# A change to a kernel

A Trainium2 kernel in raw Bass. Each change is traced through the code before it is run; then its result is given, and at the end why.

## The inputs

From the reference program:

~~~python
D_MODEL = 1024
BATCH = 1
SEQ = 512
DEPTH = 1
N_META = 16
GRID_W = 64
Q_BLOCK = 128
ROPE_THETA = 10000.0
MLA_HEADS = 4
Q_LORA = 256
KV_LORA = 128
NOPE_DIM = 128
ROPE_DIM = 64
V_DIM = 128
QK_DIM = NOPE_DIM + ROPE_DIM
GQA_HEADS = 4
GQA_KV_HEADS = 2
GQA_DIM = 128
AXIAL_HALF = GQA_DIM // 2
MLA_WIDTH = MLA_HEADS * V_DIM
GQA_WIDTH = GQA_HEADS * GQA_DIM
MIX_WIDTH = MLA_WIDTH + GQA_WIDTH
IN_SPLITS = (Q_LORA, KV_LORA, ROPE_DIM, GQA_HEADS * GQA_DIM, GQA_KV_HEADS * GQA_DIM, GQA_KV_HEADS * GQA_DIM)
IN_COLS = sum(IN_SPLITS)
IN_OFFSETS = tuple(int(o) for o in np.cumsum(IN_SPLITS)[:-1])
N_EXPERTS = 32
TOP_K = 4
D_FF = D_MODEL
SWIGLU_LIMIT = 7.0
SWIGLU_ALPHA = 1.702
RMS_EPS = 1e-6
LN_EPS = 1e-5
DEEPNORM_ALPHA = (2.0 * DEPTH) ** 0.25
DEEPNORM_BETA = (8.0 * DEPTH) ** -0.25
CHUNK = 64
N_PREV_CHUNKS = 8
BAND = (N_PREV_CHUNKS + 1) * CHUNK
HEAD_DIM = 64
H_A = 8
H_B = 4
V_DIM_B = 2 * HEAD_DIM
W_A = H_A * HEAD_DIM
QK_B = H_B * 2 * HEAD_DIM
REL_CLIP = 128
def setup_inputs(seed=0):
    out = dict(first_inputs(seed))
    for name, value in second_inputs(seed + 1).items():
        if name != "x":
            out[name + "_2"] = value
    return out
def setup_inputs(seed=0):
    import zlib
    import numpy as np
    out = dict(_drawn_inputs(seed))
    spreads = {}
    factors = {'b_router': 3.862,
     'b_gate_up': 8.0,
     'b_down': 5.836,
     'b_gate_2': 6.491,
     'rel_bias_2': 3.876,
     'lambda_q1_2': 8.0,
     'lambda_k1_2': 8.0,
     'lambda_q2_2': 64.0,
     'lambda_k2_2': 51.616,
     'subln_g_2': 5.459,
     'ln1_b_2': 2.712,
     'ln2_b_2': 2.797}
    for name, (base, spread) in spreads.items():
        noise = np.random.default_rng([zlib.crc32(name.encode()), seed]).standard_normal(out[name].shape)
        drawn = base * np.exp(spread * noise) if base else spread * noise
        out[name] = __import__('jax').numpy.asarray(drawn.astype(out[name].dtype))
    for name, factor in factors.items():
        out[name] = (out[name] * factor).astype(out[name].dtype)
    return out
~~~

## The kernel

This version passes the check below. Parts that the changes do not touch are left out, as marked.

~~~python
import math
from contextlib import ExitStack
import concourse.bass as bass
from concourse import mybir
F32 = mybir.dt.float32
I32 = mybir.dt.int32
U32 = mybir.dt.uint32
F32R = mybir.dt.float32r
ALU = mybir.AluOpType
ACT = mybir.ActivationFunctionType
AX = mybir.AxisListType
P = 128
D = 1024
KD = D // P
S = 512
NT = S // P
META = 16
L = S + META
LH = L // 2
QLORA, KVLORA, ROPE, NOPE, VDIM = 256, 128, 64, 128, 128
HM = 4
HG, HKV = 4, 2
# ... lines 23 to 25 left out
E, TOPK = 32, 4
T = 128
EMBED_ORDER = (4, 0, 1, 2, 3)
XTRA = (S * TOPK - E) // T
ITEMS = E + XTRA
# ... lines 31 to 37 stand in the diff
SW = 4096
NW, NH = 3, 2
PIECES = 4
SPLIT_A = ((4, 0), (5, 6), (6, 11))
SPLIT_B = ((7, 0), (8, 8))
# ... lines 43 to 45 left out
DH = 64
# ... lines 47 to 52 left out
CHAINS = {
    "turned_psum": [("hT_psum", 9), ("oT_psum", 8), ("h1T_psum", 8), ("x2T_psum", 8), ("o2T_psum", 8),
# ... lines 55 to 67 left out
    "copied_act": [("z_raw", 14), ("vg_raw", 5), ("qr_raw", 4), ("qn_out", 4), ("v_out", 5), ("va2_out", 4),
                   ("qa2_out", 4), ("ka2_out", 4), ("qb2_out", 4), ("kb2_out", 4), ("vb2_out", 4)],
# ... lines 70 to 74 left out
    "ln_out": [("ln0_out", 5)] + [(f"ln{n}_out", 4) for n in (1, 2, 3)] + [("ln4_out", 8)],
    "ln_gb": [(f"ln{n}_gb", 32) for n in range(5)],
    "misc_act": [("sines", 2), ("gate_exp", 4), ("lam_exp", 1), ("gT_out", 1)],
    "partner_dve": [("rope_sin", 14), ("rope2_sin", 8)],
# ... lines 79 to 87 left out
    "rope_pool": [("rope_done", 14), ("rope2_done", 8)],
}
for _t in range(4):
    CHAINS[f"tile{_t}_moved"] = [(f"x{_t}_in", 16), (f"h1_{_t}_out", 16),
                                 (f"x2_{_t}_out", 16), (f"x2_{_t}_back", 16)]
# ... lines 93 to 101 left out
def build(nc, A, out):
    ctx = ExitStack()
    with ctx:
# ... lines 105 to 115 left out
        PS = ctx.enter_context(nc.psum_tensor("PS", [P, 8, 512], F32))
        ring_at = -(-nc.sbuf_base // 32) * 32
        ring = sb("ring", [P, 2 * CS * BW])
# ... lines 119 to 136 left out
        ident, permG, permB, triu, ones = (cm[:, i, :] for i in range(5))
        EPS_LN, EPS_1, EPS_2, INV, SGN = (colc[:, i:i + 1] for i in range(5))
        TOKID1, PAD1, PMOD = colc[:, 6:10], colc[:, 10:11], colc[:, 11:12]
        def v(at, *shape, parts=P, of=act):
            n = 1
            for x in shape:
                n *= x
            a = of[0:parts, at:at + n]
            if len(shape) == 2:
                a = a.rearrange("p (a b) -> p a b", a=shape[0])
            if len(shape) == 3:
                a = a.rearrange("p (a b c) -> p a b c", a=shape[0], b=shape[1])
            return a
        def part(at, *shape, parts=P):
            return v(at, *shape, parts=parts, of=act_parts)
        HN = v(0, 5, D)
        HT = v(5120, KD, L)
        qnT = v(5120, HM, S)
        knT = v(7168, HM, L)
        qaT = v(9344, 2, S)
        kvaT = v(10368, L)
        kpe, kpe_all = v(10896, L, parts=ROPE), v(10896, L)
        qgT = v(11424, HG, S)
        kgT = v(13472, HKV, L)
        V = v(14528, 5, HM * VDIM)
        Vg = v(17088, 5, HKV * VDIM)
        qrT, qrT_all = v(18368, HM, S, parts=ROPE), v(18368, HM, S)
        Pb = v(20416, 2, L)
        PTb = v(21472, 2, 5 * P)
        sqb = v(20416, 2, 1024)
        cosM, sinM = v(22752, L, parts=ROPE), v(23280, L, parts=ROPE)
        cosG, sinG = v(23808, L), v(24336, L)
        rb = v(24864, 2, L)
# ... lines 170 to 175 stand in the diff
        wqb = ring[:, 20480:22016].rearrange("p (k c) -> p k c", k=2)
        wkvb = ring[:, 22016:23040]
        w_o_s = ring[:, 12288:20480].rearrange("p (k c) -> p k c", k=KD)
        w_o_lo = ring_parts[:, 12288:20480].rearrange("p (k c) -> p k c", k=KD)
        w_o_hi = [part(at, D) for at in (5120, 6144, 7168, 8192, 14528, 15552, 18368, 19392)]
        H1 = ring[:, 20480:24576].rearrange("p (t d) -> p t d", t=NT)
# ... lines 182 to 233 left out
        W1 = [ring[:, c * BW:(c + 1) * BW] for c in range(CH)]
        W1lo = [nc.alloc_sbuf_tensor_at(f"low{c}", [P, BW], F32R, offset=ring_at + 4 * BW * c)[:, :] for c in range(CH)]
        W1hi = [part(12288 + c * BW, BW) for c in range(CS)]
        XN = v(0, NT, D)
        qa2, ka2 = v(8192, 4, S), v(10240, 4, S)
        va2 = v(12288, NT, S)
        qb2, kb2 = v(14336, 4, S), v(16384, 4, S)
        vb2 = v(18432, NT, S)
        e1b = v(20480, 2, S)
        e2b = v(21504, 2, S)
        pt2 = v(22528, 2, S)
# ... lines 245 to 251 stand in the diff
        W2 = [ring[:, i * SW:(i + 1) * SW] for i in range(NW)]
        W2lo = [ring_parts[:, i * SW:(i + 1) * SW] for i in range(NW)]
        W2hi = [ring_parts[:, (NW + i) * SW:(NW + i + 1) * SW] for i in range(NH)]
        X2hi = part(4096, KD, S)
# ... lines 256 to 270 left out
        def slot_used(n):
            kind, c = plan_block2()[n]
            return {"in": (f"{('qa2', 'ka2', 'va2', 'qb2', 'kb2', 'vb2', 'gate0', 'gate0', 'gate1', 'gate1')[c % 10]}"
# ... lines 274 to 277 left out
        lamv = sb("lamv", [P, 4, DH])
# ... lines 279 to 289 left out
        def past(name, value):
            on, base = BASE.get(name, (name, 0))
            return sem[on], base + value
        def signal(name, by=1):
            given[name] = given.get(name, 0) + by
            return sem[BASE.get(name, (name, 0))[0]]
        def latest(name):
            return past(name, given[name])
        def put(name, b):
            on = signal(name)
            where[name, given[name]] = b
            return on
        def bank_of(name, n):
            return PS[:, where[name, n], :]
        @block.tensor
        def _(eng):
# ... lines 306 to 310 left out
            def mm(o, lhsT, rhs, first=True, last=True, **kw):
                return eng.matmul(o, lhsT, rhs, start=first, stop=last, **kw)
            def turn(src, name, freed, n=P, ident_n=P):
# ... lines 314 to 316 left out
                for j, s_ in enumerate(src):
                    ins = eng.transpose(PS[:, b, j * P:j * P + n], s_, ident[0:n, 0:n])
# ... lines 319 to 341 left out
            zb = [(ZQA, P, 0, S), (ZQA + P, P, 0, S), (ZKVA, P, 0, LH), (ZKVA, P, LH, L),
                  (ZKPE, ROPE, 0, LH), (ZKPE, ROPE, LH, L)]
            zb += [(ZQG + h * P, P, 0, S) for h in range(HG)]
            zb += [(ZKG + j * P, P, a, a + LH) for j in range(HKV) for a in (0, LH)]
            def z_block(n):
# ... lines 347 to 351 left out
                for k in range(KD):
                    ins = mm(PS[0:w, b, 0:b_ - a], w_in_s[:, k, c:c + w], HT[:, k, a:b_], k == 0, k == KD - 1)
                ins.then_inc(put("z_psum", b), 1)
            def sum_squares(j):
                eng.wait_ge(*past("squared", j + 1))
                w = S if j == 0 or 3 <= j < 7 else LH
# ... lines 358 to 360 left out
                for m in range(2 if j == 0 else 1):
                    ins = mm(PS[:, b, 0:w], ones, sqb[:, j % 2, m * S:m * S + w], m == 0, m == (j == 0))
                ins.then_inc(put("ss_psum", b), 1)
            def partner(n):
# ... lines 365 to 380 stand in the diff
                mm(PS[0:m.shape[0], b, 0:w], m, src).then_inc(put("rope_psum", b), 1)
            for n in range(7):
                z_block(n)
            for j in range(7):
# ... lines 385 to 387 left out
            for n in range(2):
                partner(n)
            for t in range(5):
# ... lines 391 to 394 left out
                for k in range(KD):
                    ins = mm(PS[0:n, b, 0:HKV * VDIM], HT[:, k, t * P:t * P + n], w_in_s[:, k, ZVG:ZCOLS],
# ... lines 397 to 401 left out
            eng.wait_ge(*past("normed", 1))
            for h in range(HM):
# ... lines 404 to 406 left out
                for k in range(2):
                    ins = mm(PS[0:ROPE, b, :], wqb[:, k, h * QK + NOPE:(h + 1) * QK], qaT[:, k, :], k == 0, k == 1)
                ins.then_inc(put("qr_psum", b), 1)
            for h in range(HM):
# ... lines 411 to 413 left out
                for k in range(2):
                    ins = mm(PS[:, b, :], wqb[:, k, h * QK:h * QK + NOPE], qaT[:, k, :], k == 0, k == 1)
                ins.then_inc(put("qn_psum", b), 1)
            for n in range(2, 6):
                partner(n)
            eng.wait_ge(*past("normed", 3))
            for h in range(HM):
                for a in range(2):
# ... lines 422 to 424 left out
                    ins = mm(PS[:, b, 0:LH], wkvb[:, h * 256:h * 256 + NOPE], kvaT[:, a * LH:(a + 1) * LH])
                    ins.then_inc(put("kn_psum", b), 1)
            wv = wkvb.rearrange("p (h c) -> p h c", h=HM)[:, :, NOPE:]
            for t in range(5):
# ... lines 429 to 432 left out
                mm(PS[0:n, b, :].rearrange("p (h c) -> p h c", h=HM), kvaT[:, t * P:t * P + n], wv).then_inc(
                    put("v_psum", b), 1)
            def scores(u):
# ... lines 436 to 442 left out
                for a in range(2):
# ... lines 444 to 446 left out
                    keys = slice(a * LH, (a + 1) * LH)
                    if h < HM:
                        mm(PS[:, b, 0:LH], qnT[:, h, t * P:(t + 1) * P], knT[:, h, keys], True, False)
                        ins = mm(PS[:, b, 0:LH], qrT_all[:, h, t * P:(t + 1) * P], kpe_all[:, keys], False, True)
                    else:
                        ins = mm(PS[:, b, 0:LH], qgT[:, h - HM, t * P:(t + 1) * P], kgT[:, (h - HM) // 2, keys])
                ins.then_inc(put("s_psum", b), 1)
            def turn_probs(u):
# ... lines 455 to 463 left out
                eng.transpose(PS[0:META, b1, 0:P], Pb[:, u % 2, 4 * P:L], ident).then_inc(put("pT_psum", b1), 1)
            def attend(u):
# ... lines 466 to 473 left out
                for j in range(5):
                    g = (h - HM) // 2
                    val = V[:, j, h * P:(h + 1) * P] if h < HM else Vg[:, j, g * P:(g + 1) * P]
                    ins = mm(PS[:, b, 0:P], PTb[:, u % 2, j * P:(j + 1) * P], val, j == 0, j == 4)
# ... lines 478 to 481 left out
                     ("oT_out", NT * g + t + 1))
            U = (HM + HG) * NT
            for u in range(U + 2):
                if u == HM * NT:
# ... lines 486 to 493 stand in the diff
                    attend(u - 2)
                if 18 <= u < 22:
                    turn_heads1(0, u - 18)
            def turn_tile(t):
# ... lines 498 to 501 left out
            def router(t):
# ... lines 503 to 508 left out
                for k in range(KD):
                    ins = mm(PS[:, b, 0:E], H1T[:, k, t * P:(t + 1) * P], wr[:, k, :], k == 0, k == KD - 1)
                ins.then_inc(put("logits_psum", b), 1)
            def project(g, t):
                eng.wait_ge(*past("oT_out", NT * g + t + 1))
                rows = slice(t * P, (t + 1) * P)
                for hf in range(2):
# ... lines 516 to 519 left out
                    for k in range(4 * g, 4 * g + 4):
                        if t == 0 and hf == 0:
                            eng.wait_ge(*past("wo_low", k + 1))
                        mm(PS[:, b, :], oThi[:, k, rows], w_o_hi[k][:, cols], k == 4 * g, False)
                        mm(PS[:, b, :], oThi[:, k, rows], w_o_lo[:, k, cols], False, False)
                        ins = mm(PS[:, b, :], oTlo[g][:, k - 4 * g, rows], w_o_hi[k][:, cols], False, k == 4 * g + 3)
# ... lines 526 to 541 left out
            def ranks(t):
                eng.wait_ge(*past("tile_routed", 3 * t + 3))
                for s_ in range(t + 1):
                    mm(PS[:, rank_bank, t * E:(t + 1) * E], triu if s_ == t else ones, Mm[:, s_, :], s_ == 0, s_ == t)
# ... lines 546 to 551 left out
            for t in range(NT):
                ins = mm(PS[0:E, rank_bank, 256:257], Mm[:, t, :], ones[:, 0:1], t == 0, t == NT - 1)
# ... lines 554 to 558 left out
            mm(PS[:, b, 0:E], xc.to_broadcast([E, P]), triu[0:E, 0:E])
            ins = mm(PS[0:E, b, 64:65], triu[0:E, 0:E], xc)
# ... lines 561 to 565 left out
            mm(PS[:, b, 0:17], ones[0:E, :], Fm[:, 0:17]).then_inc(put("extra_psum", b), 1)
# ... lines 567 to 607 left out
            def base(n):
# ... lines 609 to 615 left out
                mm(PS[:, b, :], GT[:, t, :], bd3[:, hf * 512:(hf + 1) * 512]).then_inc(put("base_psum", b), 1)
# ... lines 617 to 694 left out
            def mm3(o, lhsT, rhs, first, last):
# ... lines 696 to 698 left out
                return mm(o, ll, rh, False, last)
# ... lines 700 to 723 left out
            for c, name in enumerate(("qa2", "ka2"), 1):
                w = slot(c)
                for f in range(4):
                    b = next_bank()
                    eng.wait_ge(*free[b])
                    free[b] = past(f"{name}_out", f + 1)
                    product(b, w, block_of(f), X2, ALL, KD).then_inc(put(f"{name}_psum", b), 1)
            def beside(n):
                g, piece = n // 2, range(4 * (n % 2), 4 * (n % 2) + 4)
                name, f, b = ("qb2", "kb2", "vb2", "gate0", "gate0")[g // 4], g % 4, 6 + g % 2
                w = slot(3 + g // 4)
                if n % 2 == 0:
                    eng.wait_ge(*free[b])
                    free[b] = past(f"{name}_out" if g < 12 else "gate0_raw", f + 1 if g < 16 else f + 5)
# ... lines 738 to 743 left out
            def scores_a(q):
# ... lines 745 to 749 left out
                for e in range(2):
                    rows = slice(DH * e, DH * (e + 1))
                    mm(PS[:, e, 0:n], qa2[rows, pair, t * P:(t + 1) * P], ka2[rows, pair, 0:n]).then_inc(
# ... lines 753 to 762 left out
            def attend_a(q):
                pair, t = q // NT, q % NT
                eng.wait_ge(*past("pTa_out", q + 1))
                eng.wait_ge(*free[4])
                free[4] = past("oa_out", 2 * q + 2)
                for e in range(2):
                    h = 2 * pair + e
                    for j in range(t + 1):
# ... lines 771 to 783 stand in the diff
            for q in range(UA + 1):
                if q < UA:
# ... lines 786 to 793 stand in the diff
                    attend_a(q - 2)
            def scores_b(u):
                h, t = u // NT, u % NT
                n = (t + 1) * P
                cur[0] += cur[0] % 2
                for m in range(2):
# ... lines 800 to 802 left out
                    mm(PS[:, b, 0:n], qb2[m * DH:(m + 1) * DH, h, t * P:(t + 1) * P],
                              kb2[m * DH:(m + 1) * DH, h, 0:n]).then_inc(put("sb_psum", b), 1)
# ... lines 805 to 812 left out
            def attend_b(u):
# ... lines 814 to 820 left out
                for j in range(t + 1):
                    ins = mm(PS[:, b, 0:P], pt2[:, u % 2, j * P:(j + 1) * P], vb2[:, j, h * P:(h + 1) * P],
                             j == 0, j == t)
                ins.then_inc(put("ob_psum", b), 1)
            def turn_heads(g):
                for t in range(NT):
# ... lines 827 to 830 left out
                    for j in range(4):
                        ins = eng.transpose(PS[:, b, j * P:(j + 1) * P], XN[:, t, (4 * g + j) * P:(4 * g + j + 1) * P],
# ... lines 833 to 835 left out
            eng.wait_ge(*past("rope2_done", 8))
# ... lines 837 to 848 left out
            for br_ in range(2):
# ... lines 850 to 858 left out
                for f in range(KD):
                    b = next_bank()
                    eng.wait_ge(*free[b])
                    free[b] = past(f"branch{br_}_out", f + 1)
# ... lines 863 to 943 left out
        def _(eng):
# ... lines 945 to 955 left out
            for t in range(NT):
                eng.dma_start(HN[:, t, :], A["x"][0, t * P:(t + 1) * P, :]).then_inc(signal(f"x{t}_in", 16), 16)
# ... lines 958 to 967 left out
            eng.dma_start(wqb, A["w_q_b"][0].rearrange("(k p) c -> p k c", p=P)).then_inc(signal("wq_in", 16), 16)
            eng.dma_start(wkvb, A["w_kv_b"][0]).then_inc(signal("wq_in", 16), 16)
            eng.dma_start(v(22752, 2, L, parts=ROPE), A["c_rope_m"]).then_inc(signal("rope_in", 16), 16)
            eng.dma_start(v(23808, 2, L), A["c_rope_g"]).then_inc(signal("rope_in", 16), 16)
# ... lines 972 to 977 stand in the diff
            eng.dma_start(chunk_place(3), chunk_src(0, 3)).then_inc(sem["expert_in3"], 16)
            eng.wait_ge(*past("o_ready", 32))
            eng.dma_start(ln1G, A["ln1_g"].to_broadcast([P, D])).then_inc(signal("ln1_gb", 16), 16)
            eng.dma_start(ln1B, A["ln1_b"].to_broadcast([P, D])).then_inc(signal("ln1_gb", 16), 16)
            for m, name in enumerate(("q1", "k1", "q2", "k2")):
                eng.dma_start(lamv[:, m, :], A[f"lambda_{name}_2"].to_broadcast([P, DH])).then_inc(
# ... lines 984 to 1036 left out
            src = {"in": lambda c: col(c),
# ... lines 1038 to 1042 left out
            for n, (kind, c) in enumerate(plan_block2()):
                if n == NW:
                    eng.wait_ge(sem["added"], (n_extra + E + 1) * 16)
                    for t in range(NT):
                        eng.dma_start(XN[:, t, :], acc_d[t * P:(t + 1) * P, :]).then_inc(signal(f"sum{t}_in", 16), 16)
                    for t in range(NT):
                        eng.wait_ge(*past("ln2_out", t + 1))
                        eng.dma_start(x2_d[t * P:(t + 1) * P, :], XN[:, t, :]).then_inc(signal(f"x2_{t}_out", 16), 16)
# ... lines 1051 to 1056 left out
                eng.dma_start(slot2(n), src[kind](c)).then_inc(signal(f"slot{n % NW}_in", 16), 16)
                if n == 11:
                    for t in range(NT):
                        eng.wait_ge(*past("o2T_psum", NT + t + 1))
                        eng.wait_ge(*past(f"x2_{t}_out", 16))
                        eng.dma_start(XN[:, t, :], x2_d[t * P:(t + 1) * P, :]).then_inc(
# ... lines 1063 to 1067 left out
        def _(eng):
# ... lines 1069 to 1100 left out
            def raw(n):
# ... lines 1102 to 1105 left out
                elif n < 4:
                    A_(kvaT[:, (n - 2) * LH:(n - 1) * LH], b[:, 0:LH], ACT.Copy).then_inc(signal("z_raw"), 1)
                elif n < 6:
                    A_(kpe[:, (n - 4) * LH:(n - 3) * LH], b[0:ROPE, 0:LH], ACT.Copy).then_inc(signal("z_raw"), 1)
                elif n < 10:
                    A_(qgT[:, n - 6, :], b, ACT.Copy).then_inc(signal("z_raw"), 1)
                else:
                    j = n - 10
                    A_(kgT[:, j // 2, j % 2 * LH:(j % 2 + 1) * LH], b[:, 0:LH], ACT.Copy).then_inc(signal("z_raw"), 1)
            def rms_std(j):
# ... lines 1116 to 1118 left out
                if j >= 2:
                    eng.wait_ge(*past("normed", j - 1))
                A_(rb[:, j % 2, 0:w], b[:, 0:w], ACT.Sqrt, scale=1.0 / dim, bias=EPS_1).then_inc(signal("rms_std"), 1)
# ... lines 1122 to 1128 left out
            for t in range(5):
                n = P if t < NT else META
                eng.wait_ge(*past("vg_psum", t + 1))
                A_(Vg[0:n, t, :], bank_of("vg_psum", t + 1)[0:n, 0:HKV * VDIM], ACT.Copy).then_inc(
# ... lines 1133 to 1200 left out
            A_(S2, maskb, ACT.Sin).then_inc(signal("sines"), 1)
            A_(C2, maskb, ACT.Sin, scale=0.5).then_inc(signal("sines"), 1)
# ... lines 1203 to 1213 left out
            def turned_tile(t):
# ... lines 1215 to 1218 left out
                eng.dma_start(h1_d[t * P:(t + 1) * P, :], H1[:, t, :]).then_inc(signal(f"h1_{t}_out", 16), 16)
# ... lines 1220 to 1298 left out
            def split_weights(n):
                eng.wait_ge(*past(f"slot{n % NW}_in", 16 * (n // NW + 1)))
# ... lines 1301 to 1303 left out
            def split_piece(n, m):
                cols = slice(m * SW // PIECES, (m + 1) * SW // PIECES)
                if m == 0:
                    eng.wait_ge(*past(f"slot{n % NW}_in", 16 * (n // NW + 1)))
# ... lines 1308 to 1315 left out
            kept = {"qa2": qa2, "ka2": ka2, "va2": va2, "qb2": qb2, "kb2": kb2, "vb2": vb2}
            def keep(name, f):
                eng.wait_ge(*past(f"{name}_psum", f + 1))
                A_(kept[name][:, f, :], bank_of(f"{name}_psum", f + 1), ACT.Copy,
                   scale=DH ** -0.5 if name == "qa2" else 1.0).then_inc(signal(f"{name}_out"), 1)
# ... lines 1321 to 1345 left out
            def out_a(q):
# ... lines 1347 to 1349 left out
                if q == 0:
                    for t_ in range(NT):
                        eng.wait_ge(*past(f"x2_{t_}_out", 16))
                for e in range(2):
# ... lines 1354 to 1359 stand in the diff
                    probs_a(q)
                if q >= 2:
                    out_a(q - 2)
# ... lines 1363 to 1368 stand in the diff
            def probs_b(u):
                n = (u % NT + 1) * P
                eng.wait_ge(*past("maxb", u + 1))
                eng.wait_ge(*(past("pTb_psum", u - 1) if u >= 2 else past("pTa_psum", 2 * UA)))
                for m, e in enumerate((e1b, e2b)):
                    b = bank_of("sb_psum", 2 * u + m + 1)
                    A_(e[:, u % 2, 0:n], b[:, 0:n], ACT.Exp, scale=DH ** -0.5,
                              bias=small[:, 2 * (u % 2) + m:2 * (u % 2) + m + 1],
                              accum_out=small[:, 4 + 2 * (u % 2) + m:5 + 2 * (u % 2) + m]).then_inc(signal("expb"), 1)
            def square_b(u):
# ... lines 1379 to 1384 left out
                A_(XN[:, t, 512 + h * P:512 + (h + 1) * P], b[:, 0:P], ACT.Copy).then_inc(signal("ob_raw"), 1)
# ... lines 1386 to 1391 left out
            for u in range(UB + 2):
# ... lines 1393 to 1400 left out
                for n, at in SPLIT_B:
                    if at <= u < at + PIECES:
                        split_piece(n, u - at)
# ... lines 1404 to 1443 left out
            for t in range(NT):
                ln_std(4, t + 1, t)
                for hf in range(2):
                    cols = slice(hf * 512, (hf + 1) * 512)
                    eng.wait_ge(*past("ln4_out", 2 * t + hf + 1))
                    eng.dma_start(out[0, t * P:(t + 1) * P, cols], XN[:, t, cols]).then_inc(signal("result_out", 16), 16)
            eng.wait_ge(*past("result_out", 32 * NT))
        @block.vector
        def _(eng):
# ... lines 1453 to 1469 left out
            def affine(X, G, B, n_ln, t, pieces=1, to=None):
# ... lines 1471 to 1482 left out
                for o, x, b in zip(ends, parts_, shifts):
                    stt(o, x, rst[0:n, t:t + 1], b, ALU.mult, ALU.add).then_inc(signal(f"ln{n_ln}_out"), 1)
# ... lines 1485 to 1496 left out
            for n, t in enumerate(EMBED_ORDER):
                eng.wait_ge(*past(f"x{t}_in", 16))
# ... lines 1499 to 1506 left out
            tt(HT[:, :, S:L], bank_of("hT_psum", 1)[:, 0:KD * META].rearrange("p (k s) -> p k s", k=KD),
               across(embc[:, 0:KD]), ALU.mult).then_inc(signal("dve_step"), 1)
            eng.wait_ge(*latest("dve_step"))
            tt(HT[:, :, S:L], HT[:, :, S:L], across(embc[:, KD:2 * KD]), ALU.add).then_inc(signal("hT_dve"), 1)
            for k in range(1, KD, 2):
                eng.wait_ge(*past("hT_psum", k + 2))
                ts(HT[:, k, 0:S], bank_of("hT_psum", k + 2), embc[:, k:k + 1], embc[:, KD + k:KD + k + 1], ALU.mult,
                   ALU.add).then_inc(signal("hT_dve"), 1)
            def job(j):
                if j == 0:
                    return [qaT[:, 0, :], qaT[:, 1, :]], [gq[:, 0:1], gq[:, 1:2]], 2
                if j < 3:
                    return [kvaT[:, (j - 1) * LH:j * LH]], [gq[:, 2:3]], 2 + j
                if j < 7:
                    return [qgT[:, j - 3, :]], [gq[:, 3:4]], 4 + j
                m = j - 7
                return [kgT[:, m // 2, m % 2 * LH:(m % 2 + 1) * LH]], [gq[:, 4:5]], 4 + j
# ... lines 1524 to 1533 left out
            def scale(j):
# ... lines 1535 to 1537 left out
                eng.wait_ge(*past("rms_std", j + 1))
                eng.reciprocal(rb[:, j % 2, 0:w], rb[:, j % 2, 0:w]).then_inc(signal("dve_step"), 1)
                eng.wait_ge(*latest("dve_step"))
                for m, (x, g) in enumerate(zip(xs, gs)):
                    ins = stt(x, x, g, rb[:, j % 2, 0:w], ALU.mult, ALU.mult)
# ... lines 1543 to 1559 stand in the diff
            for j in range(11):
                square(j)
                if j:
                    scale(j - 1)
# ... lines 1564 to 1568 left out
            eng.wait_ge(*latest("normed"))
            for n in range(2, 6):
                rope_sine(n)
            for n in range(2 * HM):
                eng.wait_ge(*past("kn_psum", n + 1))
                eng.tensor_copy(knT[:, n // 2, n % 2 * LH:(n % 2 + 1) * LH], bank_of("kn_psum", n + 1)[:, 0:LH]).then_inc(
                    signal("kn_out"), 1)
            def row_max(u):
# ... lines 1577 to 1581 left out
                eng.tensor_reduce(small[:, 2 + u % 2:3 + u % 2], PS[:, b - 1:b + 1, 0:LH], AX.XY, ALU.max).then_inc(
# ... lines 1583 to 1607 left out
            U = (HM + HG) * NT
            for u in range(U + 1):
# ... lines 1610 to 1617 left out
                if u - 1 in WO_AT:
                    w_o_low(WO_AT.index(u - 1))
# ... lines 1620 to 1622 left out
            def projected(g, t):
                for hf in range(2):
# ... lines 1625 to 1627 left out
                    stt(x, bank_of("mix_psum", n + 1), rst[:, 4 * g + t:4 * g + t + 1], x, ALU.mult, ALU.add).then_inc(
# ... lines 1629 to 1636 left out
            def lam_dots():
                eng.wait_ge(*past("lam_in", 80))
                for m in range(2):
# ... lines 1640 to 1642 left out
                    eng.tensor_reduce(small[:, 42 + m:43 + m], lamv[:, 2 * m, :], AX.X, ALU.add).then_inc(
# ... lines 1644 to 1646 left out
            def routed_tile(t):
# ... lines 1648 to 1651 left out
                tt(lg[:, t, :], bank_of("logits_psum", t + 1)[:, 0:E], br, ALU.add).then_inc(signal("tile_routed"), 1)
# ... lines 1653 to 1664 left out
                eng.tensor_reduce(Mm[:, t, :], OH[:, chosen, :].rearrange("p k e -> p e k"), AX.X, ALU.add).then_inc(
# ... lines 1666 to 1702 left out
            eng.tensor_reduce(Gf, GM.rearrange("p (t k) e -> p t e k", k=TOPK), AX.X, ALU.add).then_inc(signal("gated"), 1)
# ... lines 1704 to 1708 left out
            eng.tensor_reduce(xc, xt2, AX.X, ALU.add).then_inc(signal("extras"), 1)
# ... lines 1710 to 1714 left out
            tt(R2, rank.rearrange("p (t e) -> p t e", t=NT), a32.rearrange("p (o e) -> p o e", o=1)
                      .to_broadcast([P, NT, E]), ALU.add).then_inc(signal("ranked"), 1)
# ... lines 1717 to 1723 left out
            tt(pinc, pinc, xc, ALU.add).then_inc(signal("dve_step"), 1)
            eng.wait_ge(*latest("dve_step"))
            ts(Fm[:, 0:16], iotas[0:E, 0:16], pinc, None, ALU.is_ge).then_inc(signal("extra_of"), 1)
            ts(Brow, Brow, float(T * E - T), None, ALU.add).then_inc(signal("dve_step"), 1)
# ... lines 1728 to 1731 left out
            tt(R2, R2, ge, ALU.add).then_inc(signal("dve_step"), 1)
# ... lines 1733 to 1738 left out
            eng.tensor_reduce(posf, GM, AX.X, ALU.add).then_inc(signal("dve_step"), 1)
# ... lines 1740 to 1778 left out
            ts(tl_i[:, :], listed[:, 0:ITEMS + 1], -1.0, 0.0, ALU.add, ALU.max).then_inc(signal("tokens_listed"), 1)
            ts(pad, listed[:, 0:ITEMS + 1], 0.0, PAD1, ALU.is_equal, ALU.mult).then_inc(signal("dve_step"), 1)
            eng.wait_ge(*latest("dve_step"))
            stt(to_i[:, :], listed[:, 0:ITEMS + 1], -1.0, pad, ALU.add, ALU.add).then_inc(signal("places_listed"), 1)
            eng.tensor_copy(slot_gate, listed[:, I1:2 * I1]).then_inc(signal("gates_listed"), 1)
            eng.wait_ge(*latest("gates_listed"))
            tt(slot_gate, slot_gate, listed[:, 2 * I1:3 * I1], ALU.add).then_inc(signal("gates_listed"), 1)
# ... lines 1786 to 1798 left out
            ts(lamn, lamn, -LAM_INIT, None, ALU.add).then_inc(signal("dve_step"), 1)
# ... lines 1800 to 1804 left out
            def base(n):
                x = H1[:, n // 2, n % 2 * 512:(n % 2 + 1) * 512]
                eng.wait_ge(*past(f"h1_{n // 2}_out", 16))
                eng.wait_ge(*past("base_psum", n + 1))
                stt(x, x, ALPHA, bank_of("base_psum", n + 1), ALU.mult, ALU.add).then_inc(signal("based"), 1)
# ... lines 1810 to 1879 left out
            for t in range(NT):
                eng.wait_ge(*past(f"sum{t}_in", 16))
# ... lines 1882 to 1888 left out
            def biased(q):
                pair, t = q // NT, q % NT
                n, c = (t + 1) * P, 2 * (q % 2)
                if t == 0:
                    eng.wait_ge(*past(f"bias{pair}_in", 32))
# ... lines 1894 to 1897 left out
                tt(e, PS[:, 0:2, 0:n], bias_of[pair % 2][:, :, S - n:S], ALU.add).then_inc(signal("sa_biased"), 1)
# ... lines 1899 to 1914 left out
            for q in range(UA + 1):
                if q < UA:
                    biased(q)
                if q:
# ... lines 1919 to 1930 stand in the diff
            def masked(u):
                n = (u % NT + 1) * P
                eng.wait_ge(*(past("expb", 2 * u - 2) if u >= 2 else past("proba", 2 * (UA - 1 + u))))
                eng.wait_ge(*past("sb_psum", 2 * u + 2))
                b = where["sb_psum", 2 * u + 2]
                eng.memset(PS[0:DH, b - 1:b + 1, n - DH:n], NEG).then_inc(signal("sb_masked"), 1)
# ... lines 1937 to 1940 left out
                ts(small[:, 2 * (u % 2):2 * (u % 2) + 2], small[:, 32:34], -DH ** -0.5, None, ALU.mult).then_inc(
                    signal("maxb"), 1)
            def mix_b(u):
# ... lines 1944 to 1954 left out
                stt(e1, e1, small[:, c + 4:c + 5], e2, ALU.mult, ALU.add).then_inc(signal("probb"), 1)
# ... lines 1956 to 1962 left out
            def scale_heads():
# ... lines 1964 to 1966 left out
                for t in range(NT):
                    x = XN[:, t, 512:].rearrange("p (h c) -> p h c", h=HB)
# ... lines 1969 to 1977 left out
            for u in range(UB + 2):
# ... lines 1979 to 1985 left out
                for n, at in SPLIT_B:
                    if at < u <= at + PIECES:
                        split_piece(n, u - at - 1)
# ... lines 1989 to 1991 left out
            for br_ in range(2):
# ... lines 1993 to 1995 left out
                for f in range(KD):
                    eng.wait_ge(*past(f"branch{br_}_psum", f + 1))
                    eng.wait_ge(*past(f"gate{br_}_out", f + 1))
                    tt((M2, G2)[br_][:, f, :], bank_of(f"branch{br_}_psum", f + 1), G2[:, f, :], ALU.mult).then_inc(
                        signal(f"branch{br_}_out"), 1)
# ... lines 2001 to 2009 left out
            for hf in range(2):
                for t in range(NT):
                    x = XN[:, t, hf * 512:(hf + 1) * 512]
                    eng.wait_ge(*past(f"x2_{t}_back", 16))
                    eng.wait_ge(*past("mix2_psum", NT * hf + t + 1))
                    stt(x, x, ALPHA, bank_of("mix2_psum", NT * hf + t + 1), ALU.mult, ALU.add).then_inc(
# ... lines 2016 to 2026 left out
            for half in range(2):
# ... lines 2028 to 2037 left out
                for n in range(2 * NT):
# ... lines 2039 to 2041 left out
                    stt(x, x, (ALPHA, 1.0)[half], bank_of("ff2_psum", 8 * half + n + 1), ALU.mult, ALU.add).then_inc(
# ... lines 2043 to 2050 left out
        def _(eng):
            tt, ts = eng.tensor_tensor, eng.tensor_scalar
            def shift(X, B, n_ln, nt):
                eng.wait_ge(*past(f"ln{n_ln}_gb", 32))
                for t in range(nt):
                    n = P if t < NT else META
                    eng.wait_ge(*past(f"ln{n_ln}_scaled", t + 1))
                    tt(X[0:n, t, :], X[0:n, t, :], B[0:n, :], ALU.add).then_inc(signal(f"ln{n_ln}_out"), 1)
# ... lines 2059 to 2065 left out
            for t in range(NT + 1):
                if t < NT:
                    tt(HN[:, t, :], HN[:, t, :], lnG, ALU.mult).then_inc(signal("h0_grown"), 1)
                if t:
                    eng.wait_ge(*past("h0_grown", t))
                    tt(HN[:, t - 1, :], HN[:, t - 1, :], lnB, ALU.add).then_inc(signal("h0_scaled"), 1)
            eng.wait_ge(*past("rope_in", 32))
            for n in range(14):
# ... lines 2074 to 2083 left out
                elif n < 10:
                    eng.wait_ge(*past("normed", n - 2))
                    x, c = qgT[:, n - 6, :], cosG[:, 0:S]
                else:
                    eng.wait_ge(*past("normed", n - 2))
# ... lines 2089 to 2093 left out
                tt(t1b[0:pn, 0:w], x, c, ALU.mult).then_inc(signal("pool_step"), 1)
                eng.wait_ge(*latest("pool_step"))
                eng.wait_ge(*past("rope_sin", n + 1))
                tt(x, t1b[0:pn, 0:w], kpe_sin[:, n, :] if n < 2 else rb[0:pn, n % 2, 0:w], ALU.add).then_inc(
# ... lines 2098 to 2102 left out
            eng.tensor_copy(maskb, hank.bitcast(I32)).then_inc(signal("pool_step"), 1)
            eng.wait_ge(*latest("pool_step"))
            ts(C2, maskb, INV, None, ALU.mult).then_inc(signal("pool_step"), 1)
            eng.wait_ge(*latest("pool_step"))
            ts(S2, C2, 0.15915494309189535, ROUND, ALU.mult, ALU.add).then_inc(signal("pool_step"), 1)
            eng.wait_ge(*latest("pool_step"))
            ts(S2, S2, ROUND, None, ALU.subtract).then_inc(signal("pool_step"), 1)
            eng.wait_ge(*latest("pool_step"))
            for part in TWO_PI_PARTS:
                ts(maskb, S2, -part, None, ALU.mult).then_inc(signal("pool_step"), 1)
                eng.wait_ge(*latest("pool_step"))
                tt(C2, C2, maskb, ALU.add).then_inc(signal("pool_step"), 1)
                eng.wait_ge(*latest("pool_step"))
            ts(maskb, C2, PI, -PI, ALU.min, ALU.max).then_inc(signal("angles"), 1)
# ... lines 2117 to 2123 left out
            ts(S2, S2, SGN, None, ALU.mult).then_inc(signal("pool_step"), 1)
            eng.wait_ge(*latest("pool_step"))
            tt(C2, C2, C2, ALU.mult).then_inc(signal("pool_step"), 1)
            eng.wait_ge(*latest("pool_step"))
            ts(C2, C2, -2.0, 1.0, ALU.mult, ALU.add).then_inc(signal("angles_done"), 1)
# ... lines 2129 to 2131 left out
            ts(up, up, 1.0, None, ALU.add).then_inc(signal("bias_one"), 1)
# ... lines 2133 to 2137 left out
            for t in range(NT):
                eng.wait_ge(*past(f"h1_{t}_out", 16))
# ... lines 2140 to 2154 left out
            def add_product(i):
# ... lines 2156 to 2160 left out
                eng.indirect_dma_start(out=acc_d, out_offset=bass.IndirectOffsetOnAxis(ap=to_c[:, 0:1], axis=0),
                                       in_=yb, in_offset=None, compute_op=ALU.add).then_inc(sem["added"], 16)
# ... lines 2163 to 2186 left out
                with eng.If(o < n_extra):
                    item(o + E)
            add_product(n_extra + E)
            add_product(n_extra + (E + 1))
# ... lines 2191 to 2203 stand in the diff
                eng.dma_start(to[DH:P], src[DH:P]).then_inc(signal(f"bias{pair}_in", 16), 16)
            for to in bias_of:
# ... lines 2206 to 2216 stand in the diff
            for f in range(KD):
                eng.wait_ge(*past("branch0_out", f + 1))
                eng.wait_ge(*past("branch1_out", f + 1))
                tt(M2[:, f, :], M2[:, f, :], G2[:, f, :], ALU.add).then_inc(signal("merged"), 1)
# ... lines 2221 to 2287 left out
~~~

## The check

Each version is built for the chip and then run in the instruction-level simulator with its race detector on. The run must end, and the outputs must be finite and agree with the reference within bounds. A version can fail by a data race, a semaphore race, a deadlock, NaN or inf, wrong values, a read of memory that it has not written, or a refusal by the build. The simulator fills memory that was never written with NaN and refuses most reads of bytes that still belong to an earlier tile.

## Change 1, to the kernel above

~~~diff
--- before.py
+++ after.py
@@ -31,7 +31,7 @@
 ALPHA = 2.0 ** 0.25
 LN_EPS, RMS1, RMS2 = 1e-5, 1e-6, 1e-5
 NEG = -1e30
-ROPE_AT = (2, 3, 4, 6, 7, 8, 10, 11)
+ROPE_AT = (6, 7, 8, 9, 12, 13, 14, 15)
 BW = 2048
 CH = 12
 CS = 6
@@ -170,6 +170,9 @@
         t1b = v(25920, L)
         kpe_sin = v(4096, 2, LH, parts=ROPE)
         lnG, lnB = v(14528, D), v(15552, D)
+        gqa_rows, partner_rows = v(11424, HG * S + HKV * L), ring[:, 8192:8192 + HG * S + HKV * L]
+        qg_partner = partner_rows[:, 0:HG * S].rearrange("p (h s) -> p h s", h=HG)
+        kg_partner = partner_rows[:, HG * S:].rearrange("p (h s) -> p h s", h=HKV)
         w_in_s = ring[:, 0:KD * ZCOLS].rearrange("p (k c) -> p k c", k=KD)
         oThi = ring_parts[:, 8192:8192 + KD * S].rearrange("p (k s) -> p k s", k=KD)
         oTlo = [part(9216, 4, S), part(22528, 4, S)]
@@ -245,7 +248,7 @@
         e4 = v(20480, 2, 2, S)
         p4 = v(22528, 2, S)
         bias_of = [v(23552, 2, S), v(25600, 2, S)]
-        cosb, sinb = XN[:, 0:2, 512:], XN[:, 2:4, 512:]
+        sinb = XN[:, :, 512:]
         C2, S2 = v(24576, S), v(25088, S)
         hank = v(25600, S)
         maskb = v(26112, S)
@@ -365,16 +368,9 @@
                 if n < 2:
                     eng.wait_ge(*past("z_raw", 6))
                     m, src, w = permG[0:ROPE, 0:ROPE], kpe[:, n * LH:(n + 1) * LH], LH
-                elif n < 6:
+                else:
                     eng.wait_ge(*past("qr_raw", n - 1))
                     m, src, w = permG[0:ROPE, 0:ROPE], qrT[:, n - 2, :], S
-                elif n < 10:
-                    eng.wait_ge(*past("normed", n - 2))
-                    m, src, w = permG, qgT[:, n - 6, :], S
-                else:
-                    eng.wait_ge(*past("normed", n - 2))
-                    j = n - 10
-                    m, src, w = permG, kgT[:, j // 2, j % 2 * LH:(j % 2 + 1) * LH], LH
                 b = next_bank()
                 eng.wait_ge(*free[b])
                 free[b] = past("rope_sin", n + 1)
@@ -486,8 +482,6 @@
                     eng.wait_ge(*past("rope_done", 14))
                 if u < U:
                     scores(u)
-                if u < 8:
-                    partner(6 + u)
                 if 1 <= u <= U:
                     turn_probs(u - 1)
                 if u >= 2:
@@ -771,13 +765,6 @@
                         ins = mm(PS[:, 4, e * DH:(e + 1) * DH], p4[:, e, j * P:(j + 1) * P],
                                  va2[:, j, h * DH:(h + 1) * DH], j == 0, j == t)
                     ins.then_inc(put("oa_psum", 4), 1)
-            def partner2(n):
-                name = "qb2" if n < 4 else "kb2"
-                eng.wait_ge(*past(f"{name}_out", n % 4 + 1))
-                b = 5
-                eng.wait_ge(*free[b])
-                free[b] = past("rope2_sin", n + 1)
-                mm(PS[:, b, :], permB, (qb2 if n < 4 else kb2)[:, n % 4, :]).then_inc(put("rope2_psum", b), 1)
             UA = HA // 2 * NT
             for name in ("qa2", "ka2", "va2"):
                 eng.wait_ge(*past(f"{name}_out", 4))
@@ -786,8 +773,6 @@
                     scores_a(q)
                     for n in beside_a(q):
                         beside(n)
-                    if q in ROPE_AT:
-                        partner2(ROPE_AT.index(q))
                 if 1 <= q <= UA:
                     turn_a(q - 1)
                 if 2 <= q <= UA:
@@ -972,6 +957,10 @@
             eng.dma_start(w_o_s, A["w_o"][0].rearrange("(k p) c -> p k c", p=P)).then_inc(signal("wo_in", 16), 16)
             eng.wait_ge(*past("z_psum", 14))
             eng.wait_ge(*past("vg_psum", 5))
+            eng.wait_ge(*past("normed", 11))
+            for at in range(0, P, 32):
+                eng.dma_start(partner_rows[at:at + 32, :], gqa_rows[at ^ 32:(at ^ 32) + 32, :]).then_inc(
+                    signal("partners_in", 16), 16)
             for c in range(3):
                 eng.dma_start(chunk_place(c), chunk_src(0, c)).then_inc(sem[f"expert_in{c}"], 16)
             eng.wait_ge(*past("rope_done", 14))
@@ -1354,6 +1343,19 @@
                     h, c = 2 * pair + e, 8 + 2 * (q % 2) + e
                     A_(XN[:, t, h * DH:(h + 1) * DH], bank_of("oa_psum", 2 * q + 1)[:, e * DH:(e + 1) * DH], ACT.Copy,
                        scale=small[:, c:c + 1]).then_inc(signal("oa_out"), 1)
+            def partner_rows2(m):
+                x = (qb2, kb2)[m]
+                eng.wait_ge(*past(("qb2_out", "kb2_out")[m], 4))
+                if m == 0:
+                    for t in range(NT):
+                        eng.wait_ge(*past(f"x2_{t}_out", 16))
+                    eng.wait_ge(*past("sinb_zero", NT))
+                else:
+                    eng.wait_ge(*past("rope2_done", 4))
+                for at in (0, DH):
+                    for a, b in ((0, 8), (8, 0)):
+                        eng.dma_start(sinb[at + b:at + b + 8], x[at + a:at + a + 8]).then_inc(
+                            signal(f"partners{m}_in", 16), 16)
             UA = HA // 2 * NT
             for q in range(UA + 1):
                 if q < UA:
@@ -1363,6 +1365,8 @@
                 for n in beside_a(q) if q < UA else ():
                     if n % 2:
                         keep(("qb2", "kb2", "vb2")[n // 8], n // 2 % 4)
+                    if n in (7, 15):
+                        partner_rows2(n // 8)
                 for n, at in SPLIT_A:
                     if at <= q < at + PIECES:
                         split_piece(n, q - at)
@@ -1543,17 +1547,20 @@
                     if m == len(xs) - 1:
                         ins.then_inc(signal("normed"), 1)
             def rope_sine(n):
-                eng.wait_ge(*past("rope_psum", n + 1))
-                b = bank_of("rope_psum", n + 1)
+                if n < 6:
+                    eng.wait_ge(*past("rope_psum", n + 1))
+                    b = bank_of("rope_psum", n + 1)
+                else:
+                    eng.wait_ge(*past("partners_in", 64))
                 if n < 2:
                     o, x, s_ = kpe_sin[:, n, :], b[0:ROPE, 0:LH], sinM[:, n * LH:(n + 1) * LH]
                 elif n < 6:
                     o, x, s_ = rb[0:ROPE, n % 2, 0:S], b[0:ROPE, :], sinM[:, 0:S]
                 elif n < 10:
-                    o, x, s_ = rb[:, n % 2, 0:S], b, sinG[:, 0:S]
+                    o, x, s_ = rb[:, n % 2, 0:S], qg_partner[:, n - 6, :], sinG[:, 0:S]
                 else:
                     a = n % 2 * LH
-                    o, x, s_ = rb[:, n % 2, 0:LH], b[:, 0:LH], sinG[:, a:a + LH]
+                    o, x, s_ = rb[:, n % 2, 0:LH], kg_partner[:, (n - 10) // 2, a:a + LH], sinG[:, a:a + LH]
                 if n >= 4:
                     eng.wait_ge(*past("rope_done", n - 1))
                 tt(o, x, s_, ALU.mult).then_inc(signal("rope_sin"), 1)
@@ -1919,12 +1926,8 @@
                     take_a(q - 1)
                 if q in ROPE_AT:
                     n = ROPE_AT.index(q)
-                    if n >= 2:
-                        eng.wait_ge(*past("rope2_done", n - 1))
-                    else:
-                        eng.wait_ge(*past(f"x2_{2 + n}_out", 16))
-                    eng.wait_ge(*past("rope2_psum", n + 1))
-                    tt(sinb[:, n % 2, :], bank_of("rope2_psum", n + 1), S2, ALU.mult).then_inc(signal("rope2_sin"), 1)
+                    eng.wait_ge(*past(f"partners{n // 4}_in", 64))
+                    tt(sinb[:, n % 4, :], sinb[:, n % 4, :], S2, ALU.mult).then_inc(signal("rope2_sin"), 1)
                 for n, at in SPLIT_A:
                     if at < q <= at + PIECES:
                         split_piece(n, q - at - 1)
@@ -2191,13 +2194,11 @@
             eng.sem_inc(sem["pool_passed"], 1)
             def rotate(n):
                 name, x = ("qb2", qb2[:, n % 4, :]) if n < 4 else ("kb2", kb2[:, n % 4, :])
-                if n < 2:
-                    eng.wait_ge(*past(f"x2_{n}_out", 16))
-                eng.wait_ge(*past(f"{name}_out", n % 4 + 1))
-                tt(cosb[:, n % 2, :], x, C2, ALU.mult).then_inc(signal("pool_step"), 1)
+                eng.wait_ge(*past(f"partners{n // 4}_in", 64))
+                tt(x, x, C2, ALU.mult).then_inc(signal("pool_step"), 1)
                 eng.wait_ge(*latest("pool_step"))
                 eng.wait_ge(*past("rope2_sin", n + 1))
-                tt(x, cosb[:, n % 2, :], sinb[:, n % 2, :], ALU.add).then_inc(signal("rope2_done"), 1)
+                tt(x, x, sinb[:, n % 4, :], ALU.add).then_inc(signal("rope2_done"), 1)
             def load_bias(pair):
                 to, src = bias_of[pair % 2], A["c_bias"][2 * pair:2 * pair + 2].rearrange("h p s -> p h s")
                 eng.dma_start(to[0:DH, :, 0:S - DH], src[0:DH, :, 0:S - DH]).then_inc(signal(f"bias{pair}_in", 16), 16)
@@ -2206,11 +2207,15 @@
                 eng.memset(to[0:DH, :, S - DH:S], NEG).then_inc(signal("bias_masked"), 1)
             load_bias(0)
             load_bias(1)
+            eng.wait_ge(*past("x2T_psum", 2 * NT))
+            for t in range(NT):
+                eng.wait_ge(*past(f"x2_{t}_out", 16))
+                eng.memset(sinb[:, t, :], 0.0).then_inc(signal("sinb_zero"), 1)
             for n in range(8):
-                if n == 3:
+                if n == 0:
                     eng.wait_ge(*past("sa_biased", NT))
                     load_bias(2)
-                if n == 6:
+                if n == 4:
                     eng.wait_ge(*past("sa_biased", 2 * NT))
                     load_bias(3)
                 rotate(n)
~~~

### Trace

1. The hunks in order.
- `ROPE_AT` becomes (6,7,8,9,12,13,14,15).
- New views: `gqa_rows` (act columns 11424..14528), `partner_rows` (ring columns 8192..11296), and its two sub-views.
- `cosb` goes. `sinb` becomes all four tiles of `XN` columns 512..1023.
- `partner(n)` keeps only n<6. The calls `partner(6+u)`, `partner2` and its bank 5 use go.
- The sync queue gains four 32-row DMAs on `partners_in`, behind `normed` 11.
- ACT gains `partner_rows2`, four 8-row DMAs on `partners{m}_in`, called after n=7 and n=15.
- DVE `rope_sine` for n≥6 reads the ring. The block 2 step multiplies `sinb` in place by `S2`.
- Pool `rotate` works in place on qb2/kb2, zeroes `sinb` first (`sinb_zero`), and loads bias pairs 2 and 3 at n=0 and n=4.

2. Shapes in block 1. HG·S + HKV·L = 2048 + 1056 = 3104. `qgT` is 11424..13472 and `kgT` is 13472..14528, so `gqa_rows` covers exactly both. `kg_partner[:, (n-10)//2, a:a+LH]` for n=10 is j=0, columns 0..264; n=13 is j=1, 264..528. These match Pool's kgT halves by the same n. For at=0,32,64,96 the source is 32,0,96,64, which is rotate-half inside each axial 64. The contents of `permG` are in unprinted lines; a sign held there would be lost. In block 2 the sign is in `S2` through `SGN`, which suggests bare permutations.

3. Do the partner bytes of the ring still belong to something? ZCOLS is 1472, so `w_in_s` ends at 11776 and covers them. Its readers are `z_block` and the vg matmuls, and the DMAs wait `z_psum` 14 and `vg_psum` 5. `w_o_s` starts at 12288 and `wqb` at 20480. Chunks 0..3, by the `W1` layout, end at 8192. No live neighbour is touched.

4. Is the source complete? `eng.wait_ge(*past("normed", 11))` covers all eleven jobs, since `normed` rises once per job with its last write. Pool later overwrites `x` in place, but first waits `rope_sin` n+1, and `rope_sine` waits `partners_in` 64 = 4×16. The DMA skill page warns that only the full count means landed; here the full total of all four is awaited, so no partial count matters.

5. When are the partner bytes reused? `oThi` is ring 8192..12288. Its data come from `turn_heads1(0, u-18)`, first issued on PE at u=18, after PE waits `rope_done` 14 at u=16. `rope_done` 14 follows `rope_sin` 14, hence DVE's last ring read. Ordered through those counts.

6. Could block 1 stall? Sync waits on `normed` 11, which DVE reaches from inputs queued earlier: the printed wq, wkv and rope loads precede it. DVE's later rope steps wait `partners_in` and `rope_done` n-1. PE no longer waits there until u=16. Nothing on the cycle leads back to chunks 0..2, which now queue behind the partner DMAs. No loop among the printed waits.

7. PSUM after the removals. Removing `next_bank()` calls shifts later banks, but readers look the bank up with `bank_of` or `where`, and each writer waits `free[b]`. `free[b]` now holds `rope_sin` only for n<6, still signalled by DVE. In the second block bank 5 merely loses a user. `rope_sin` stays at 14 and `rope2_sin` at 8, as CHAINS prints.
The chain entry for `rope_psum`, if any, is not printed. It now counts 6 instead of 14; a chain member placed after it could have a base too high. The line is left out, so no fault can be rested on it. The creation of semaphores for the new names is likewise unprinted.

8. Who owns `XN` columns 512.. when Pool zeroes them? Pool waits `past("x2T_psum", 2 * NT)`, all eight transposes, and each `x2_{t}_out` 16 before its memset, so PE reads and the store are over. `out_a` writes columns h·64 with h≤7, below 512. `ob_raw` writes at 512 and above come only after PE's wait on `rope2_done` 8.

9. The first ACT call, m=0. It waits `qb2_out` 4, all x2 stores and `sinb_zero` 4. Destinations are rows 0..7 from 8..15, 8..15 from 0..7, and the same at 64. Both sides are [8,4,512], with partitions in dim 0. Other rows hold the memset zero, so the multiply by `S2` reads no unwritten byte.
Is `S2` finished for DVE? Pool waits `pool_step` after the `SGN` multiply and later issues the memsets; `sinb_zero` leads to the DMA and then to `partners0_in`. That closes it transitively.

10. DVE at q=6 runs n=0: it waits `partners0_in` 64 and scales `sinb[:,0]`. Pool `rotate(0)` also waits 64 before `tt(x, x, C2)`, so the DMA has read qb2. It waits `pool_step`, then `rope2_sin` 1, then adds into x. The step between two Pool instructions has its wait. At q=9 n=3 follows alike.

11. The second call, m=1, reuses `sinb`. It waits `rope2_done` 4, after Pool's fourth add, which follows DVE's fourth write. Rows outside the rotation hold 0·S2 = 0 and stay zero; the 32 rotated rows are refilled. DVE n=4 at q=12 waits `partners1_in` 64; n=7 falls at q=15, inside range(17).

12. Can ACT's wait for `rope2_done` 4 deadlock? It needs DVE through q=9. `beside_a` is not printed. The old PE wait in `partner2(7)` put n=15 by q=11; 24 pieces over 16 trips suggest about q=10. With ACT at q=10, `probs_a(9)` is already issued, so PE's `turn_a(8)` and DVE's q=9 step need nothing later from ACT. Even at q=9, `biased(9)` precedes ACT's `probs_a(9)`, and `take_a(8)` needs nothing from ACT's trip 9. Only n=15 at q≤7 would be troubling, and the printed lines do not show that.
For n=7, q≤6 follows from the old `partner2(3)` wait; ACT there needs only Pool's memsets, which precede any Pool wait on `sa_biased`.

13. Bias reloads. At n=0 Pool waits `sa_biased` 4, reached at DVE q=3, and reloads pair 0's buffer for q=8. At n=4 it waits 8 and loads pair 3 for q=12, after `rotate(3)` freed by DVE q=9. Both are ahead of need and neither waits on the trip it feeds. C2 and S2 at 24576..25600 lie between the two bias buffers.

14. Operand legality: the DMAs are fp32 to fp32 in SBUF with no cast; the DVE inputs share start partition 0; Pool touches only SBUF. The partner copy is exact, so precision does not fall.

15. Weighing: no fault follows from the printed lines. The riskiest access is the second refill of `sinb` by ACT, closed by `eng.wait_ge(*past("rope2_done", 4))`. The remaining risk is the unprinted chains, `permG` and `beside_a`. The forecast is a pass.

Verdict before the run: it passes the check (chance of passing: 77 in 100).

### Result

The version passed the check. It also gave the right result on a Trainium2 chip.

## Why change 1 passed

A near version failed with a data race:

~~~text
RaceCondition: Single-core race (core 0)
WRITE(act) without proper synchronization with prior op READ(act) which is PE instruction #6413, but this WRITE is only synchronized with PE instructions through #6408.
Prior Instruction I-2209 :  PE Matmult wait:S[mats_in]>=16 out=[dt.float32@PS_set+2560:[[4096, 128], [1, 128]]] in=[dt.float32@cm_set:[[640, 128], [1, 128]], dt.float32@act_set+512:[[26624, 128], [1, 128]]] start_tensor_calc=True stop_tensor_calc=True is_transpose=True tile_size=(128, 128) tile_position=(0, 0) 
Current Instruction I-10566 :  PL Memset wait:S[tile0_moved]>=48 out=[dt.float32@act_set+512:[[26624, 128], [1, 512]]] mode=Const constant=0  update:S[sinb_zero]++1
~~~

From that version to this one:

~~~diff
--- before.py
+++ after.py
@@ -32,5 +32,5 @@
 LN_EPS, RMS1, RMS2 = 1e-5, 1e-6, 1e-5
 NEG = -1e30
-ROPE_AT = (5, 6, 7, 8, 12, 13, 14, 15)
+ROPE_AT = (6, 7, 8, 9, 12, 13, 14, 15)
 BW = 2048
 CH = 12
@@ -2208,12 +2208,13 @@
             load_bias(0)
             load_bias(1)
+            eng.wait_ge(*past("x2T_psum", 2 * NT))
             for t in range(NT):
                 eng.wait_ge(*past(f"x2_{t}_out", 16))
                 eng.memset(sinb[:, t, :], 0.0).then_inc(signal("sinb_zero"), 1)
             for n in range(8):
-                if n == 1:
+                if n == 0:
                     eng.wait_ge(*past("sa_biased", NT))
                     load_bias(2)
-                if n == 6:
+                if n == 4:
                     eng.wait_ge(*past("sa_biased", 2 * NT))
                     load_bias(3)
~~~

The weakest place is the early zeroing of `sinb`, which is now all of `XN[:, :, 512:]`. PE still reads those columns as `x2` when it transposes them into `x2T_psum`, and the store counted by `x2_{t}_out` says nothing about those reads.

The rule is the checker's, stated in the message: a write must be ordered after an earlier read by another engine. In the near version the Pool Memset I-10566, at `act_set+512`, waits only `S[tile0_moved]>=48`. That is `x2_0_out` 16 on top of the two 16s listed before it. PE's transpose I-2209 reads 128 columns from the same offset as PE instruction #6413, while the write is ordered only through #6408.

The passing version adds `eng.wait_ge(*past("x2T_psum", 2 * NT))` before the loop. It demands 2·4 = 8, the full count `CHAINS` prints, so all the transposes have ended before the first memset. The other lines that differ, `ROPE_AT` and the values of `n` at which bias pairs 2 and 3 load, act on DVE or come after the memsets on Pool, so they do not order that memset.

In the kernel before change 1 the same columns were first written later. Pool's `cosb` write waited on `qb2_out`, and DVE's `sinb` write on `rope2_psum`. Both follow PE work issued after these transposes, and the PSUM skill page says matmuls complete in program order.

The trace in hindsight. The deciding step is 8: it asks who still reads `XN` columns from 512 and closes it with `past("x2T_psum", 2 * NT)`, the wait the near version lacked. Step 15 instead ranks the second refill of `sinb` as riskiest; the passing run reported no race there, and no run shown drops that wait.

Steps 2, 3, 7 and 12 lean on left-out lines: `permG`, `chunk_place`, the chain entries and `beside_a`. The pass settles their doubts for this build: no lost sign, no chain base that breaks a wait, no hang.

To carry over. When a change moves the first write of a reused buffer earlier and drops waits on later results, check that the remaining waits cover every engine that still reads the old contents; a finished store of those bytes does not show that PE has finished reading them.
